# A change to a kernel

A Trainium2 kernel in Tile for eight cores. Each change is traced through the code before it is run; then its result is given, and at the end why.

## The inputs

From the reference program:

~~~python
D_MODEL = 1024
BATCH = 1
SEQ = 1024
DEPTH = 2
GRID_W = 64
N_MIXERS = 2
NA_HEADS = 16
NA_HEAD_DIM = D_MODEL // NA_HEADS
NA_KH = 8
NA_KW = 16
DA_HEADS = 8
DA_HEAD_DIM = D_MODEL // (2 * DA_HEADS)
Q_BLOCK = 128
T5_BUCKETS = 32
T5_MAX_DIST = 128
D_FF = 2816
CONV_WIDTH = 3
PLE_DIM = 256
N_NORMS = 5
N_A_LAYERS = (DEPTH + 1) // 2
N_B_LAYERS = DEPTH // 2
EPS = 1e-6
kernel_name = "hybrid_natten_diffattn_convglu_encoder"
_drawn_inputs = setup_float32
def setup_float32(seed: int = 0) -> dict:
    key = jax.random.key(0)
    ks = jax.random.split(key, 20)
    f32 = jnp.float32
    D, F = D_MODEL, D_FF
    nrm = lambda k, s: jax.random.normal(k, s, f32)
    return {
        'x': nrm(ks[0], (BATCH, SEQ, D)),
        'p': nrm(ks[1], (DEPTH, BATCH, SEQ, PLE_DIM)),
        'norm_g': 1.0 + 0.05 * nrm(ks[2], (DEPTH, N_NORMS, D)),
        'na_w_qkv': nrm(ks[3], (N_A_LAYERS, D, 3 * D)) * D ** -0.5,
        'na_rpb': 0.1 * nrm(ks[4], (N_A_LAYERS, NA_HEADS, 2 * NA_KH - 1, 2 * NA_KW - 1)),
        'na_w_o': nrm(ks[5], (N_A_LAYERS, D, D)) * D ** -0.5,
        'da_w_qkv': nrm(ks[6], (N_B_LAYERS, D, 3 * D)) * D ** -0.5,
        'da_lambda': 0.1 * nrm(ks[7], (N_B_LAYERS, 4, DA_HEAD_DIM)),
        'da_subln_g': 1.0 + 0.05 * nrm(ks[8], (N_B_LAYERS, 2 * DA_HEAD_DIM)),
        'da_w_o': nrm(ks[9], (N_B_LAYERS, D, D)) * D ** -0.5,
        't5_table': 0.1 * nrm(ks[10], (T5_BUCKETS, DA_HEADS)),
        'ffn_w_in': nrm(ks[11], (DEPTH, D, 2 * F)) * D ** -0.5,
        'ffn_conv_w': nrm(ks[12], (DEPTH, CONV_WIDTH, F)) * CONV_WIDTH ** -0.5,
        'ffn_conv_b': 0.02 * nrm(ks[13], (DEPTH, F)),
        'ffn_w_out': nrm(ks[14], (DEPTH, F, D)) * F ** -0.5,
        'ple_w_gate': nrm(ks[15], (DEPTH, D, D)) * D ** -0.5,
        'ple_w_proj': nrm(ks[16], (DEPTH, PLE_DIM, D)) * PLE_DIM ** -0.5,
    }
def setup_float32(seed=0):
    import zlib
    import numpy as np
    out = dict(_drawn_inputs(seed))
    spreads = {}
    factors = {'t5_table': 3.679, 'ffn_conv_b': 3.834}
    for name, (base, spread) in spreads.items():
        noise = np.random.default_rng([zlib.crc32(name.encode()), seed]).standard_normal(out[name].shape)
        drawn = base * np.exp(spread * noise) if base else spread * noise
        out[name] = __import__('jax').numpy.asarray(drawn.astype(out[name].dtype))
    for name, factor in factors.items():
        out[name] = (out[name] * factor).astype(out[name].dtype)
    return out
def setup_inputs():
    return {k: jnp.asarray(v).astype(jnp.bfloat16) for k, v in setup_float32(0).items()}
~~~

## The kernel

This version passes the check below. Parts that the changes do not touch are left out, as marked.

~~~python
from contextlib import ExitStack
import numpy as np
from concourse import bass, mybir
from concourse.libnrt import PhysicalAddress, get_dma_mask_from_physical
BF = mybir.dt.bfloat16
F32 = mybir.dt.float32
A = mybir.AluOpType
AF = mybir.ActivationFunctionType
GROUP = [list(range(8))]
D = 1024
NCH = 11
EPS = 1e-6
LAMBDA_INIT = 0.8 - 0.6 * float(np.exp(-0.3))
NEG = -1.0e30
T5_RUNS = [(-1023, 15), (-90, 14), (-63, 13), (-45, 12), (-31, 11), (-22, 10), (-15, 9), (-11, 8), (-7, 7),
           (-6, 6), (-5, 5), (-4, 4), (-3, 3), (-2, 2), (-1, 1), (0, 0), (1, 17), (2, 18), (3, 19), (4, 20),
           (5, 21), (6, 22), (7, 23), (8, 24), (12, 25), (16, 26), (23, 27), (32, 28), (46, 29), (64, 30), (91, 31)]
def input_shard_spec():
    c8 = ("core_a", "core_b", "hbm")
    return {
        "p": (None, None, c8, None),
        "na_rpb": (None, c8, None, None),
        "t5_table": (None, c8),
        "ffn_conv_w": (None, None, "hbm"),
        "ffn_conv_b": (None, "hbm"),
        "ffn_w_out": (None, "hbm", None),
    }
def _np_bf16(a):
    import ml_dtypes
    return np.asarray(a, dtype=np.float32).astype(ml_dtypes.bfloat16)
def _onehot():
    oh = np.zeros((32, 2048), np.float32)
    ends = [r for r, _ in T5_RUNS[1:]] + [1024]
    for (s, b), e in zip(T5_RUNS, ends):
        oh[b, s + 1023:e + 1023] = 1.0
    return oh
def _mask():
    qc = 63 - np.arange(64)
    cs = np.clip(qc - 8, 0, 48)
    kc = np.arange(64)
    ok = (kc[None] >= cs[:, None]) & (kc[None] < cs[:, None] + 16)
    m = np.where(ok, 0.0, NEG).astype(np.float32)
    return np.concatenate([m, m], 0)
def kernel(tc, ins, outs):
    nc = tc.nc
    pid = nc.partition_id()
# ... lines 47 to 49 left out
    x_d = ins["x"]
    identity_d = nc.inline_tensor(_np_bf16(np.eye(128)), name="c_ident")
# ... lines 52 to 54 left out
    rpb_s = nc.dram_tensor("rpb_s", [1, 1088], BF)
    t5_s = nc.dram_tensor("t5_s", [1, 2304], BF)
    with ExitStack() as es:
        cp = es.enter_context(tc.sbuf_pool(name="const", bufs=1))
# ... lines 59 to 63 left out
        xall = b16.tile([128, 8, 1024], BF, name="xall", tag="b16")
        wqkv0 = cp.tile([128, 8, 3, 128], BF, name="wqkv0")
        wqkv1 = cp.tile([128, 8, 3, 128], BF, name="wqkv1")
        ident = cp.tile([128, 128], BF, name="ident")
        flip = cp.tile([128, 128], BF, name="flip")
        mask = cp.tile([128, 64], BF, name="mask")
        prm = [cp.tile([128, 128], BF, name=f"prm{l}") for l in range(2)]
        zero = cp.tile([1, 96], BF, name="zero")
        neghalf = cp.tile([128, 8], F32, name="neghalf")
        def load_prm(l, eng):
            eng.dma_start(out=prm[l][88:128, :], in_=ins["norm_g"][l].rearrange("n (k p) -> (n k) p", p=128))
            eng.dma_start(out=prm[l][0:33, :], in_=ins["ffn_conv_w"][l].rearrange("t (j p) -> (t j) p", p=128))
            eng.dma_start(out=prm[l][33:44, :], in_=ins["ffn_conv_b"][l].rearrange("(j p) -> j p", p=128))
        def load_qkv(w, src, j):
            nc.sync.dma_start(out=w[:, :, j, :],
                              in_=src[0, :, bass.ds(pid * 128 + j * 1024, 128)].rearrange("(k p) c -> p k c", p=128))
        nc.gpsimd.memset(zero[:], 0.0)
        for l in range(2):
            nc.gpsimd.memset(prm[l][:], 0.0)
        nc.gpsimd.memset(neghalf[:], -0.5)
        for t in range(2):
            nc.sync.dma_start(out=xall[:, t, :], in_=x_d[0, t * 128:(t + 1) * 128, :])
        nc.scalar.dma_start(out=rpb_s[0, 64:994], in_=ins["na_rpb"][0].rearrange("h r c -> (h r c)"))
        nc.scalar.dma_start(out=rpb_s[:, 0:64], in_=zero[:, 0:64])
        nc.scalar.dma_start(out=rpb_s[:, 994:1088], in_=zero[:, 0:94])
        nc.scalar.dma_start(out=ident[:], in_=identity_d[:, :])
        load_qkv(wqkv0, ins["na_w_qkv"], 1)
        for t in range(2, 4):
            nc.sync.dma_start(out=xall[:, t, :], in_=x_d[0, t * 128:(t + 1) * 128, :])
        load_prm(0, nc.sync)
        load_qkv(wqkv0, ins["na_w_qkv"], 0)
        nc.sync.dma_start(out=mask[:], in_=mask_d[:, :])
        tg = [wk.tile([128, 468], BF, name=f"tg{h}", tag="wT") for h in range(2)]
        te = cp.tile([128, 2, 14, 64], BF, name="te", tag="te")
        ti = [cp.tile([128, 9, 64], BF, name=f"ti{h}") for h in range(2)]
        for h in range(2):
            for rho in range(2):
                src = bass.AP(tensor=rpb_s, offset=(h * 15 + 1 - rho) * 31 + 16, ap=[[1, 64], [1, 467]])
                nc.sync.dma_start(out=tg[h][(1 - rho) * 64:(2 - rho) * 64, 0:467], in_=src)
        load_qkv(wqkv0, ins["na_w_qkv"], 2)
        for t in range(4, 8):
            nc.sync.dma_start(out=xall[:, t, :], in_=x_d[0, t * 128:(t + 1) * 128, :])
        nc.sync.dma_start(out=flip[:], in_=flip_d[:, :])
        def make_table(h):
            a = tg[h][:, 0:64]
            win = bass.AP(tensor=a.tensor, offset=a.offset, ap=[list(a.ap[0]), [31, 14], [1, 64]])
            nc.gpsimd.tensor_tensor(out=te[:, h], in0=win,
                                    in1=mask[:].unsqueeze(1).to_broadcast([128, 14, 64]), op=A.add)
        def make_table2(h):
            nc.gpsimd.tensor_copy(ti[h][:], te[:, h, 2:11, :])
            nc.gpsimd.memset(ti[h][64:128, 8, :], NEG)
            nc.gpsimd.memset(ti[h][0:64, 0, :], NEG)
        xres = ap_.tile([128, 1024], BF, name="xres", tag="xres")
        gb = [[None, None], [None, None]]
        def load_gb(l):
            for i, n in enumerate((1, 3)):
                g = cp.tile([128, 1024], BF, name=f"gb{l}{i}", tag=f"gb{i}")
                nc.sync.dma_start(out=g[:], in_=ins["norm_g"][l, n:n + 1, :].to_broadcast([128, 1024]))
                gb[l][i] = g
        def load_big(src):
            ts = []
            for q in range(4):
                t = wp.tile([128, 2, 1024], BF, name="wff", tag="wff")
                nc.sync.dma_start(out=t[:], in_=src[256 * q:256 * (q + 1), :].rearrange("(k p) c -> p k c", p=128))
                ts.append(t)
            return ts
        def load_win(l, cols):
            t = wp.tile([128, 8, 256], BF, name="wff", tag="wff")
            at = 0
            for c0, n in cols:
                nc.sync.dma_start(out=t[:, :, at:at + n],
                                  in_=ins["ffn_w_in"][l, :, bass.ds(par * 1408 + c0, n)]
                                  .rearrange("(k p) c -> p k c", p=128))
                at += n
            return t
        def load_wout(l, g):
            n = 2 if g < 5 else 1
            t = wp.tile([128, 2, 1024], BF, name="wff", tag="wff")
            nc.sync.dma_start(out=t[:, 0:n, :], in_=ins["ffn_w_out"][l, 256 * g:256 * g + 128 * n, :]
                              .rearrange("(k p) c -> p k c", p=128))
            return t
        def load_tail1(l, wo_src):
            w = {}
            w["wo"] = load_big(wo_src)
            w["proj"] = wp.tile([128, 2, 1024], BF, name="wff", tag="wff")
            nc.sync.dma_start(out=w["proj"][:], in_=ins["ple_w_proj"][l].rearrange("(k p) c -> p k c", p=128))
            w["p"] = cp.tile([128, 256], BF, name=f"p{l}", tag="p")
            nc.sync.dma_start(out=w["p"][:], in_=ins["p"][l, 0])
            val, gate = {}, {}
            for kind, g in (("v", 0), ("v", 1), ("v", 2), ("g", 0), ("g", 1), ("v", 3), ("g", 2), ("v", 4), ("g", 3),
                            ("g", 4)):
                t = load_win(l, [((2816 if kind == "v" else 0) + 256 * g, 256)])
                for i in range(2):
                    (val if kind == "v" else gate)[2 * g + i] = t[:, :, i * 128:(i + 1) * 128]
            t = load_win(l, [(1280, 128), (2816 + 1280, 128)])
            gate[10], val[10] = t[:, :, 0:128], t[:, :, 128:256]
            w["val"], w["gate"] = val, gate
            return w
        def load_tail2(l, w):
            w["out"] = [load_wout(l, g) for g in range(6)]
            w["plegate"] = load_big(ins["ple_w_gate"][l])
        W0 = load_tail1(0, ins["na_w_o"][0])
        nc.sync.dma_start(out=xres[:], in_=x_d[0, bass.ds(pid * 128, 128), :])
        load_gb(0)
        for j in range(3):
            load_qkv(wqkv1, ins["da_w_qkv"], j)
        load_prm(1, nc.sync)
        t5 = cp.tile([128, 4], BF, name="t5")
        nc.gpsimd.memset(t5[:], 0.0)
        oh = cp.tile([128, 512], BF, name="oh")
        for q in range(4):
            nc.sync.dma_start(out=t5[32 * q:32 * q + 32, q:q + 1], in_=ins["t5_table"][:, :])
            nc.sync.dma_start(out=oh[32 * q:32 * q + 32, :], in_=onehot_d[:, 512 * q:512 * q + 512])
        lam = cp.tile([128, 4, 64], BF, name="lam")
        nc.sync.dma_start(out=lam[:], in_=ins["da_lambda"].rearrange("o a d -> o (a d)").to_broadcast([128, 256]))
        sg = cp.tile([128, 1], BF, name="sg")
        nc.sync.dma_start(out=sg[:], in_=ins["da_subln_g"].rearrange("o d -> d o"))
        S32 = 1.0 / 32.0
        def sq_act(src, acc, scale=S32):
            n = src.shape[-1]
            jk = wk.tile([128, 1024], BF, name="jkA", tag="jkA", bufs=1)
            nc.scalar.activation(jk[:, 0:n], src, AF.Square, scale=scale, accum_out=acc)
        def sq_dve(src, acc, scale, init):
            n = src.shape[-1]
            jk = ap_.tile([128, 1024], BF, name="jkD", tag="pp")
            nc.vector.tensor_tensor_reduce(out=jk[:, 0:n], in0=src, in1=src, scale=scale, scalar=init,
                                           op0=A.mult, op1=A.add, accum_out=acc)
        def pow_sum(a, b):
            w = a.shape[-1]
            s = st.tile([128, w], F32, name="psum_", tag=f"psum{w}")
            nc.gpsimd.tensor_tensor(out=s[:], in0=a, in1=b, op=A.add)
            r = st.tile([128, w], F32, name="prs", tag=f"prs{w}")
            nc.gpsimd.tensor_tensor(out=r[:], in0=s[:], in1=neghalf[:, 0:w], op=A.pow)
            return r
        def pow_eps(a, eps):
            w = a.shape[-1]
            s = st.tile([128, w], F32, name="psum_", tag=f"psum{w}")
            nc.gpsimd.tensor_scalar(out=s[:], in0=a, scalar1=eps, scalar2=None, op0=A.add)
            r = st.tile([128, w], F32, name="prs", tag=f"prs{w}")
            nc.gpsimd.tensor_tensor(out=r[:], in0=s[:], in1=neghalf[:, 0:w], op=A.pow)
            return r
        prmT = []
        def make_prm(l, pt):
            nc.tensor.transpose(pt[:, 0:128], prm[l][:], ident[:])
            t = cp.tile([128, 128], F32, name=f"prmT{l}")
            nc.vector.tensor_copy(t[:], pt[:, 0:128])
            prmT.append(t)
        def gcols(l, n, k, m=1):
            return prmT[l][:, 88 + n * 8 + k:88 + n * 8 + k + m]
        def hilo(r, w):
            hi = st.tile([128, w], BF, name="hi", tag=f"hi{w}")
            nc.vector.tensor_copy(hi[:], r)
            lo = st.tile([128, w], BF, name="lo", tag=f"lo{w}")
            nc.vector.tensor_tensor(out=lo[:], in0=r, in1=hi[:], op=A.subtract)
            return hi, lo
        def spread(dst, hi, lo, w):
            for t in range(w):
                for n, x in enumerate((hi, lo)):
                    nc.tensor.matmul(dst[:, t, :], lhsT=x[:, t:t + 1].to_broadcast([128, 128]), rhs=ident[:],
                                     start=(n == 0), stop=(n == 1))
        def rev(ap):
            return ap.rearrange("p (c j) -> p c j", j=128)[:, :, ::-1]
        def evac_q(dst, pq, rb):
            nc.vector.scalar_tensor_tensor(out=dst.rearrange("p (c j) -> p c j", j=128), in0=rev(pq), scalar=0.125,
                                           in1=rev(rb), op0=A.mult, op1=A.mult)
        QT = ap_.tile([128, 1024], BF, name="QT", tag="QT")
        KT = ap_.tile([128, 1024], BF, name="KT", tag="KT")
        V = ap_.tile([128, 8, 128], BF, name="V", tag="V")
        hT = b16.tile([128, 8, 1024], BF, name="hT", tag="b16")
        osend = ap_.tile([128, 8, 128], BF, name="osend0", tag="osend")
        class Nat:
            def __init__(self, c, tiles):
                self.c, self.tiles = c, tiles
                if c < 2:
                    self.r0, self.nr, self.joff = 0, 8, 6 - 2 * c
                elif c >= 6:
                    self.r0, self.nr, self.joff = 8, 8, 14 - 2 * c
                else:
                    self.r0, self.nr, self.joff = 2 * c - 4, 9, None
                self.nk, self.k0 = self.nr * 64, self.r0 * 64
                self.E, self.PT = [None, None], [None, None]
                self.sm = st.tile([128, 2], F32, name="sm", tag="sm2")
            def scores(self):
                c, nk, k0 = self.c, self.nk, self.k0
                self.S = [self.tiles("S") for _ in range(2)]
                for n0 in range(0, nk, 512):
                    n1 = min(nk, n0 + 512)
                    for h in range(2):
                        nc.tensor.matmul(self.S[h][:, n0:n1], lhsT=QT[h * 64:(h + 1) * 64, c * 128:(c + 1) * 128],
                                         rhs=KT[h * 64:(h + 1) * 64, k0 + n0:k0 + n1], start=True, stop=True)
            def soft(self, h):
                nk = self.nk
                bias = ti[h][:] if self.joff is None else te[:, h, self.joff:self.joff + 8, :]
                sb = wk.tile([128, 576], F32, name="sb", tag="sb1")
                nm = st.tile([128, 1], F32, name="nm", tag="nm")
                nc.vector.tensor_tensor_reduce(out=sb[:, 0:nk], in0=self.S[h][:, 0:nk],
                                               in1=bias.rearrange("p r c -> p (r c)"), scale=-1.0, scalar=3.0e38,
                                               op0=A.add, op1=A.min, accum_out=nm[:])
                E = wk.tile([128, 576], BF, name="E", tag="E", bufs=2)
                nc.scalar.activation(E[:, 0:nk], sb[:, 0:nk], AF.Exp, bias=nm[:], scale=-1.0,
                                     accum_out=self.sm[:, h:h + 1])
                self.E[h] = E
            def turn(self, h, cpy):
                nk, E = self.nk, self.E[h]
                pt = self.tiles("pt")
                PT = wk.tile([128, 5, 128], BF, name="PT", tag="PT")
# ... lines 270 to 278 left out
            def values(self):
# ... lines 280 to 282 left out
                for h in range(2):
                    PT = self.PT[h]
# ... lines 285 to 291 left out
                rr = st.tile([128, 2], F32, name="rr", tag="rr")
                nc.vector.reciprocal(out=rr[:], in_=self.sm[:])
                o = wk.tile([128, 128], BF, name="o", tag="o")
# ... lines 295 to 299 left out
        with tc.psum_pool(name="psA", bufs=2, reuse_waits="tile") as ps:
            def trt(name="tr"):
                return ps.tile([128, 512], BF, name=name, tag="tr", bufs=2)
            def ft(name="f"):
                return ps.tile([128, 512], F32, name=name, tag="f", bufs=6)
            def tilesA(kind):
                return trt() if kind == "pt" else ft()
            make_prm(0, trt())
            rs, pks = [], []
            def squares(half):
                ss = st.tile([128, 4], F32, name="ss", tag="ss4")
                return ss
            def evac(k, half, pt):
                dst = hT[:, k, half * 512:(half + 1) * 512]
                if k % 2 == 0:
                    nc.scalar.activation(dst, pt[:], AF.Copy, scale=gcols(0, 0, k))
                else:
                    nc.vector.tensor_scalar(out=dst, in0=pt[:], scalar1=gcols(0, 0, k), scalar2=None, op0=A.mult)
            def turn_x(half, ks):
                for k in ks:
                    pt = trt()
                    for t4 in range(4):
                        nc.tensor.transpose(pt[:, t4 * 128:(t4 + 1) * 128],
                                            xall[:, half * 4 + t4, k * 128:(k + 1) * 128], ident[:])
                    evac(k, half, pt)
            def proj(half, j):
                sl = slice(half * 512, (half + 1) * 512)
                p = ft()
                for k in range(8):
                    nc.tensor.matmul(p[:], lhsT=wqkv0[:, k, j, :], rhs=hT[:, k, sl], start=(k == 0), stop=(k == 7))
                return p
            def projv(half):
                pv = ft()
                for t4 in range(4):
                    t = half * 4 + t4
                    for k in range(8):
                        nc.tensor.matmul(pv[:, t4 * 128:(t4 + 1) * 128], lhsT=hT[:, k, t * 128:(t + 1) * 128],
                                         rhs=wqkv0[:, k, 2, :], start=(k == 0), stop=(k == 7))
                return pv
            def rnorm(half, ss):
                r = pow_eps(ss[:], EPS)
                hi, lo = hilo(r[:], 4)
                return r, hi, lo
            def spread_r(half, hi, lo):
                rb_p = ft()
                spread(rb_p[:].rearrange("p (t q) -> p t q", t=4), hi, lo, 4)
                rb = wk.tile([128, 512], F32, name="rb", tag="t2")
                nc.scalar.copy(rb[:], rb_p[:])
                return rb
            def evac_v(half, pv, r):
                for t4 in range(4):
                    nc.scalar.activation(V[:, half * 4 + t4, :], pv[:, t4 * 128:(t4 + 1) * 128], AF.Copy,
                                         scale=r[:, t4:t4 + 1])
            ss = st.tile([128, 4], F32, name="ss", tag="ss4")
            sq_act(xall[:, 0, :], ss[:, 0:1])
            sq_dve(xall[:, 1, :], ss[:, 1:2], 1.0 / D, 0.0)
            sq_act(xall[:, 2, :], ss[:, 2:3])
            turn_x(0, range(8))
            sq_dve(xall[:, 3, :], ss[:, 3:4], 1.0 / D, 0.0)
            r, hi, lo = rnorm(0, ss)
            make_table(0)
            make_table(1)
            pk = proj(0, 1)
            pq = proj(0, 0)
            rb = spread_r(0, hi, lo)
            nc.vector.tensor_tensor(out=KT[:, 0:512], in0=pk[:], in1=rb[:], op=A.mult)
            evac_q(QT[:, 0:512], pq[:], rb[:])
            pv = projv(0)
            evac_v(0, pv, r)
            ss = st.tile([128, 4], F32, name="ss", tag="ss4")
# ... lines 370 to 398 left out
        with tc.psum_pool(name="psB", bufs=2, reuse_waits="tile") as ps:
            def tilesB(kind):
                if kind == "S":
                    return ps.tile([128, 576], F32, name="S", tag="S")
                if kind == "pt":
                    return ps.tile([128, 640], BF, name="pt", tag="pt")
                return ps.tile([128, 256], F32, name="po", tag="po")
# ... lines 406 to 409 left out
            for c in range(3, 9):
# ... lines 411 to 420 left out
                cur = nxt
        def a2a(cc, sem, osend, orecv):
            inc = cc.remote_dma_broadcast_einops(orecv[:], osend[:], remote_sem=sem, rearrange="R p S f -> S p R f")
            cc.wait_inc(sem, inc, acquire=[orecv[:]])
        def swap(cc, sem, dst, src):
            for arm in tc.SwitchCoreId([mybir.EngineType.Pool], n=128):
                phys = arm.pa.phys
                pa = PhysicalAddress.from_phys(phys ^ 1)
                cc.remote_dma(dst, src, remote_sem=sem, pid=pa.pnc, routing_id=pa.rid,
                              dma_engine_mask=get_dma_mask_from_physical(phys, phys ^ 1))
            cc.wait_inc(sem, 16, acquire=[dst])
        def gather(cc, sem, dst, src):
            inc = cc.remote_dma_broadcast_einops(dst, src, remote_sem=sem, repeat="R p f -> S p R f")
            cc.wait_inc(sem, inc, acquire=[dst])
        def recv_bufs(l):
            b = {}
            b["o"] = ap_.tile([128, 8, 128], BF, name=f"orecv{l}", tag="orecv")
            b["h2"] = ap_.tile([128, 8, 130], BF, name=f"h2P{l}", tag="h2P")
            b["y"] = [ap_.tile([128, 512], BF, name=f"yr{l}{n}", tag=f"yr{n}") for n in range(2)]
            b["every"] = ap_.tile([128, 10, 16], BF, name=f"every{l}")
            nc.gpsimd.memset(b["every"][:], 0.0)
            return b, [b["o"][:], b["h2"][:], b["y"][0][:], b["y"][1][:], b["every"][:]]
        TT = cp.tile([128, 1920], BF, name="TT", tag="te")
        lamn = cp.tile([128, 1], F32, name="lamn")
        subg = cp.tile([128, 1], F32, name="subg")
        def layer1_prep(pt, y):
            make_prm(1, pt)
            brow = cp.tile([128, 4, 4], BF, name="brow")
# ... lines 449 to 454 left out
            sl_ = st.tile([128, 2], F32, name="sl", tag="sl")
            lj = wk.tile([128, 64], F32, name="lj", tag="lj", bufs=1)
# ... lines 457 to 459 left out
            el = st.tile([128, 2], F32, name="el", tag="el")
# ... lines 461 to 464 left out
        class Tail:
            def __init__(self, l, W, osend, res, cc, sems, B, ps):
                self.l, self.W, self.osend, self.res = l, W, osend, res
                self.cc, self.sems, self.B, self.ps = cc, sems, B, ps
            def a(self, name="a"):
                return self.ps.tile([128, 512], F32, name=name, tag="a", bufs=3)
            def b(self, name="b"):
                return self.ps.tile([128, 512], F32, name=name, tag="b", bufs=3)
            def tr(self, name="tr"):
                return self.ps.tile([128, 1024], BF, name=name, tag="tr", bufs=2)
            def ppart(self):
                W = self.W
                pT = wk.tile([128, 2, 128], BF, name="pT", tag="pT", bufs=1)
# ... lines 478 to 481 left out
                pp = ap_.tile([128, 1024], BF, name="pp", tag="pp")
# ... lines 483 to 486 left out
                        nc.tensor.matmul(y[:], lhsT=pT[:, k, :], rhs=W["proj"][:, k, n * 512:(n + 1) * 512],
                                         start=(k == 0), stop=(k == 1))
                    nc.scalar.activation(pp[:, n * 512:(n + 1) * 512], y[:], AF.Copy, scale=0.5)
            def norm_first(self, y, g):
                self.tmp = wk.tile([128, 1024], F32, name="tmp", tag="sb1")
                self.ss = st.tile([128, 2], F32, name="ssn", tag="ssn")
                sq_act(y[:], self.ss[:, 0:1])
                self.sse = st.tile([128, 1], F32, name="sse", tag="sse")
                nc.gpsimd.tensor_scalar(out=self.sse[:], in0=self.ss[:, 0:1], scalar1=EPS, scalar2=None, op0=A.add)
                nc.vector.tensor_tensor(out=self.tmp[:, 0:512], in0=y[:], in1=g[:, 0:512], op=A.mult)
            def norm_second(self, y, g):
                sq_act(y[:], self.ss[:, 1:2])
                nc.vector.tensor_tensor(out=self.tmp[:, 512:1024], in0=y[:], in1=g[:, 512:1024], op=A.mult)
                return pow_sum(self.sse[:], self.ss[:, 1:2])
            def add(self, outt, r, res, n):
                s = slice(n * 512, (n + 1) * 512)
                nc.vector.scalar_tensor_tensor(out=outt[:, s], in0=self.tmp[:, s], scalar=r[:], in1=res[:, s],
                                               op0=A.mult, op1=A.add)
            def project(self):
# ... lines 506 to 508 left out
                hO = ap_.tile([128, 8, 130], BF, name=f"h2O{l}", tag="h2O")
                nc.gpsimd.memset(hO[:, :, 0:1], 0.0)
                nc.gpsimd.memset(hO[:, :, 129:130], 0.0)
                x1 = ap_.tile([128, 1024], F32, name=f"x1{l}", tag=("xA", "xB")[l])
# ... lines 513 to 522 left out
                ss = st.tile([128, 2], F32, name="ssx", tag="ssx")
                sse = st.tile([128, 1], F32, name="sse", tag="sse")
# ... lines 525 to 530 left out
                h = wk.tile([128, 1024], BF, name="hn", tag="h", bufs=4)
                pts = [self.tr(), self.tr()]
                for n in range(2):
# ... lines 534 to 538 left out
                    self.evac4(pts[n], l, 2, n, lambda k, m: hO[:, k:k + m, 1:129])
            def evac4(self, pt, l, norm, n, dst):
                k = n * 4
                for i in range(2):
                    nc.scalar.activation(dst(k + i, 1), pt[:, i * 128:(i + 1) * 128].unsqueeze(1), AF.Copy,
                                         scale=gcols(l, norm, k + i))
                nc.vector.tensor_tensor(out=dst(k + 2, 2), in0=pt[:, 256:512].rearrange("p (k t) -> p k t", k=2),
                                        in1=gcols(l, norm, k + 2, 2).unsqueeze(2).to_broadcast([128, 2, 128]),
                                        op=A.mult)
            def share(self):
                l, hO, hP, every = self.l, self.hO, self.B["h2"], self.B["every"]
                edges = ap_.tile([128, 16], BF, name=f"edges{l}")
                ev = edges[:].rearrange("p (k e) -> p k e", e=2)
                swap(self.cc, self.sems[1], hP[:], hO[:])
                nc.vector.tensor_copy(ev[:, :, 0:1], hO[:, :, 1:2])
                nc.vector.tensor_copy(ev[:, :, 1:2], hO[:, :, 128:129])
                inc = self.cc.remote_dma_broadcast_einops(every[:, 1:9, :], edges[:], remote_sem=self.sems[2],
                                                          repeat="R p f -> S p R f")
                self.cc.wait_inc(self.sems[2], inc, acquire=[every[:]])
                evv = every[:].rearrange("p s (k e) -> p s k e", e=2)
                for h, c in ((hO, pid), (hP, mate)):
                    nc.vector.tensor_copy(h[:, :, 0:1],
                                          evv[:, bass.ds(c, 1), :, 1:2].rearrange("p s k e -> p (s k) e"))
                    nc.vector.tensor_copy(h[:, :, 129:130],
                                          evv[:, bass.ds(c + 2, 1), :, 0:1].rearrange("p s k e -> p (s k) e"))
            def ffn(self):
# ... lines 565 to 567 left out
                def do_val(g, sides):
                    if g not in vals:
                        vals[g] = self.a("pv")
                    v = vals[g][:].rearrange("p (i s t) -> p i s t", i=2, s=2)
                    for i in range(2 if g < 5 else 1):
                        for s in sides:
                            for k in range(8):
                                nc.tensor.matmul(v[:, i, s, :], lhsT=W["val"][2 * g + i][:, k, :],
                                                 rhs=(hO, hP)[s][:, k, 1:129], start=(k == 0), stop=(k == 7))
                gv = ap_.tile([128, NCH, 2, 128], BF, name="gv", tag="gv")
                P = prmT[l]
# ... lines 579 to 581 left out
                load_tail2(l, W)
                for g in range(6):
                    if g < 3:
                        do_val(g, (1,))
                    n = 2 if g < 5 else 1
                    t2 = wk.tile([128, 2, 2, 128], F32, name="t2", tag="t2")
                    for i in range(n):
# ... lines 589 to 592 left out
                                nc.tensor.matmul(pg[:, s, :], lhsT=W["gate"][j][:, k, :], rhs=(hO, hP)[s][:, k, :],
                                                 start=(k == 0), stop=(k == 7))
                        t0 = wk.tile([128, 2, 128], F32, name="t0", tag="t0")
                        nc.scalar.activation(t0[:], pg[:, :, 1:129], AF.Identity, scale=P[:, 11 + j:12 + j],
                                             bias=P[:, 33 + j:34 + j])
                        t1 = wk.tile([128, 2, 128], F32, name="t1", tag="t1")
# ... lines 599 to 602 left out
                    ge = wk.tile([128, 2, 2, 128], BF, name="ge", tag="ge")
# ... lines 604 to 608 left out
                def wout(py, s, n, stop):
                    for j in range(NCH):
                        nc.tensor.matmul(py[:], lhsT=gv[:, j, s, :],
                                         rhs=W["out"][j // 2][:, j % 2, n * 512:(n + 1) * 512],
                                         start=(j == 0), stop=(stop and j == NCH - 1))
                xh = ap_.tile([128, 1024], F32, name=f"xh{l}", tag="xC")
                nc.vector.tensor_tensor(out=xh[:], in0=x1[:], in1=self.pp[:], op=A.add)
                ys = [ap_.tile([128, 512], BF, name=f"ys{l}{n}", tag=f"ys{n}") for n in range(2)]
# ... lines 617 to 629 left out
                xb = wk.tile([128, 1024], BF, name="xb", tag="h", bufs=4)
                h4T = ap_.tile([128, 8, 128], BF, name=f"h4T{l}", tag="hkT")
                x2p = ap_.tile([128, 1024], F32, name=f"x2{l}", tag=("xB", "xA")[l])
                pts = [self.tr(), self.tr()]
                ss = st.tile([128, 2], F32, name="ssx", tag="ssx")
                sse = st.tile([128, 1], F32, name="sse", tag="sse")
# ... lines 636 to 649 left out
            def ple(self, q, h4T, r4, x2p, dst):
                s = slice(q * 256, (q + 1) * 256)
                y = self.b("yg")
                for k in range(8):
                    nc.tensor.matmul(y[:, 0:256], lhsT=h4T[:, k, :], rhs=self.W["plegate"][k // 2][:, k % 2, s],
                                     start=(k == 0), stop=(k == 7))
                th = wk.tile([128, 256], BF, name="th", tag="t0")
                nc.scalar.activation(th[:], y[:, 0:256], AF.Tanh, scale=r4[:])
                u = wk.tile([128, 256], BF, name="u", tag="t1")
                nc.vector.tensor_tensor(out=u[:], in0=th[:], in1=self.pp[:, s], op=A.mult)
                nc.vector.tensor_tensor(out=dst, in0=u[:], in1=x2p[:, s], op=A.add)
                return u
        osend1 = ap_.tile([128, 8, 128], BF, name="osend1", tag="osend")
        QT1 = ap_.tile([128, 1024], BF, name="QT1", tag="QT")
        KT1 = ap_.tile([128, 1024], BF, name="KT1", tag="KT")
        V1 = ap_.tile([128, 8, 128], BF, name="V1", tag="V")
        h1T = ap_.tile([128, 8, 128], BF, name="h1T")
        B0, sh0 = recv_bufs(0)
        with tc.psum_pool(name="psT0", bufs=1, reuse_waits="tile") as ps:
            with tc.collective(replica_groups=GROUP, shared_outs=sh0, sems=5) as cc:
                T = Tail(0, W0, osend, xres, cc, cc.sems, B0, ps)
# ... lines 671 to 674 left out
            xg = b16.tile([128, 4, 8, 256], BF, name="xg", tag="b16")
            fin = b16.tile([128, 4, 8, 256], BF, name="fin", tag="b16")
            rg3 = ap_.tile([128, 8, 1], F32, name="rg")
# ... lines 678 to 681 left out
            xb3 = wk.tile([128, 1024], BF, name="xb3", tag="h", bufs=4)
            x3 = ap_.tile([128, 1024], F32, name="x30", tag="xA")
            ss4 = st.tile([128, 4], F32, name="ssq", tag="ss4")
# ... lines 685 to 698 left out
            st1 = st.tile([128, 1], F32, name="st1", tag="st1")
            nc.vector.tensor_reduce(out=st1[:], in_=ss4[:], axis=mybir.AxisListType.X, op=A.add)
            rown = pow_eps(st1[:], EPS)
            gather(cc, cc.sems[4], rg3[:], rown[:])
            W1 = load_tail1(1, ins["da_w_o"][0])
            load_gb(1)
            pq = [T.a("pq") for _ in range(2)]
            pk = [T.b("pk") for _ in range(2)]
            pv = [T.a("pv0"), T.b("pv1")]
            for q in range(4):
# ... lines 709 to 715 left out
                if q == 3:
                    hi, lo = hilo(rg, 8)
                    rb1 = wk.tile([128, 1024], F32, name="rb1", tag="sb1")
                    for half in range(2):
                        rbp = T.ps.tile([128, 512], F32, name="rbp", tag="tr", bufs=2)
# ... lines 721 to 736 left out
        with tc.psum_pool(name="psI", bufs=1, reuse_waits="tile") as ps:
            class Dif:
                def __init__(self, i):
                    self.i = i
                    self.E, self.dg, self.sm = [None, None], [None, None], [None, None]
                def scores(self):
                    i = self.i
                    self.S = [ps.tile([128, 1024], F32, name="S", tag="S", bufs=2) for _ in range(2)]
                    for n in range(2):
                        for m in range(2):
                            nc.tensor.matmul(self.S[m][:, n * 512:(n + 1) * 512],
                                             lhsT=QT1[m * 64:(m + 1) * 64, i * 128:(i + 1) * 128],
                                             rhs=KT1[m * 64:(m + 1) * 64, n * 512:(n + 1) * 512], start=True,
                                             stop=True)
                def mx(self, m):
                    i = self.i
                    self.sb = wk.tile([128, 1024], F32, name="sb1", tag="sb1")
                    self.nm = st.tile([128, 1], F32, name="nm", tag="nm")
                    nc.vector.tensor_tensor_reduce(out=self.sb[:], in0=self.S[m][:],
                                                   in1=TT[:, 896 - 128 * i:1920 - 128 * i], scale=-1.0, scalar=3.0e38,
                                                   op0=A.add, op1=A.min, accum_out=self.nm[:])
                def exp(self, m):
                    e = wk.tile([128, 1024], BF, name="e", tag="h", bufs=4)
                    sm = st.tile([128, 1], F32, name="sm", tag="sm")
                    nc.scalar.activation(e[:], self.sb[:], AF.Exp, bias=self.nm[:], scale=-1.0, accum_out=sm[:])
                    self.E[m], self.sm[m] = e, sm
                def diag(self, m):
                    r = st.tile([128, 1], F32, name="r", tag="r")
                    nc.vector.reciprocal(out=r[:], in_=self.sm[m][:])
                    d = wk.tile([128, 128], BF, name="d", tag="d", bufs=4)
                    if m == 0:
                        nc.gpsimd.tensor_scalar(out=d[:], in0=flip[:], scalar1=r[:], scalar2=None, op0=A.mult)
                    else:
                        nc.gpsimd.tensor_scalar(out=d[:], in0=flip[:], scalar1=r[:], scalar2=lamn[:], op0=A.mult,
                                                op1=A.mult)
                    self.dg[m] = d
                def combine(self):
                    pw = ps.tile([128, 8, 128], F32, name="pw", tag="pw")
                    for j in range(8):
                        for m in range(2):
                            nc.tensor.matmul(pw[:, j, :], lhsT=self.E[m][:, j * 128:(j + 1) * 128],
                                             rhs=self.dg[m][:], start=(m == 0), stop=(m == 1))
                    self.wT = wk.tile([128, 8, 128], BF, name="wT", tag="wT")
                    nc.scalar.copy(self.wT[:], pw[:])
                def values(self):
                    self.po = ps.tile([128, 128], F32, name="po", tag="po")
                    for j in range(8):
                        nc.tensor.matmul(self.po[:], lhsT=self.wT[:, j, :], rhs=V1[:, j, :], start=(j == 0),
                                         stop=(j == 7))
                    ss = st.tile([128, 1], F32, name="sso", tag="sso")
                    sq_act(self.po[:], ss[:], float(128 ** -0.5))
                    self.r = pow_eps(ss[:], EPS)
                def send(self):
                    o = wk.tile([128, 128], BF, name="o", tag="o")
                    nc.vector.tensor_scalar(out=o[:], in0=self.po[:], scalar1=self.r[:], scalar2=None, op0=A.mult)
                    pot = ps.tile([128, 128], BF, name="pot", tag="pot")
                    nc.tensor.transpose(pot[:], o[:], ident[:])
                    nc.vector.tensor_scalar(out=osend1[:, self.i, :], in0=pot[:], scalar1=subg[:], scalar2=None,
                                            op0=A.mult)
# ... lines 796 to 813 left out
        with tc.psum_pool(name="psT1", bufs=1, reuse_waits="tile") as ps:
            T = Tail(1, W1, osend1, x3, cc, cc.sems[5:10], B1, ps)
            T.project()
            h4T, r4, x2p = T.ffn()
            xf = ap_.tile([128, 1024], BF, name="xf", tag="xres")
            for q in range(4):
                s = slice(q * 256, (q + 1) * 256)
                T.ple(q, h4T, r4, x2p, xf[:, s])
                gather(cc, cc.sems[10 + q], fin[:, q], xf[:, s])
                nc.sync.dma_start(out=out[0].rearrange("(r p) f -> p r f", p=128)[:, :, s], in_=fin[:, q])
            es_cc.close()
~~~

## The check

Each version is built for the chip and then run in the instruction-level simulator with its race detector on. The run must end, and the outputs must be finite and agree with the reference within bounds. A version can fail by a data race, a semaphore race, a deadlock, NaN or inf, wrong values, a read of memory that it has not written, or a refusal by the build. The simulator fills memory that was never written with NaN and refuses most reads of bytes that still belong to an earlier tile. Tile gives a tile its slot at its first write; tiles of one tag take their slots in the order in which the code first writes them, while other ready work may be reordered; a deadlock over slots is found when the kernel is built.

## Change 1, to the kernel above

~~~diff
--- before.py
+++ after.py
@@ -1,7 +1,7 @@
 from contextlib import ExitStack
 import numpy as np
 from concourse import bass, mybir
-from concourse.libnrt import PhysicalAddress, get_dma_mask_from_physical
+from concourse.libnrt import PhysicalAddress, get_dma_mask_from_physical, logical_to_physical_core_id
 BF = mybir.dt.bfloat16
 F32 = mybir.dt.float32
 A = mybir.AluOpType
@@ -68,7 +68,6 @@
         flip = cp.tile([128, 128], BF, name="flip")
         mask = cp.tile([128, 64], BF, name="mask")
         prm = [cp.tile([128, 128], BF, name=f"prm{l}") for l in range(2)]
-        zero = cp.tile([1, 96], BF, name="zero")
         neghalf = cp.tile([128, 8], F32, name="neghalf")
         def load_prm(l, eng):
             eng.dma_start(out=prm[l][88:128, :], in_=ins["norm_g"][l].rearrange("n (k p) -> (n k) p", p=128))
@@ -77,21 +76,21 @@
         def load_qkv(w, src, j):
             nc.sync.dma_start(out=w[:, :, j, :],
                               in_=src[0, :, bass.ds(pid * 128 + j * 1024, 128)].rearrange("(k p) c -> p k c", p=128))
-        nc.gpsimd.memset(zero[:], 0.0)
+        wz = cp.tile([128, 128], BF, name="wz")
+        nc.vector.memset(wz[:], 0.0)
         for l in range(2):
             nc.gpsimd.memset(prm[l][:], 0.0)
         nc.gpsimd.memset(neghalf[:], -0.5)
-        for t in range(2):
+        for t in range(4):
             nc.sync.dma_start(out=xall[:, t, :], in_=x_d[0, t * 128:(t + 1) * 128, :])
+        nc.scalar.dma_start(out=ident[:], in_=identity_d[:, :])
+        load_prm(0, nc.scalar)
+        load_qkv(wqkv0, ins["na_w_qkv"], 1)
         nc.scalar.dma_start(out=rpb_s[0, 64:994], in_=ins["na_rpb"][0].rearrange("h r c -> (h r c)"))
-        nc.scalar.dma_start(out=rpb_s[:, 0:64], in_=zero[:, 0:64])
-        nc.scalar.dma_start(out=rpb_s[:, 994:1088], in_=zero[:, 0:94])
-        nc.scalar.dma_start(out=ident[:], in_=identity_d[:, :])
-        load_qkv(wqkv0, ins["na_w_qkv"], 1)
-        for t in range(2, 4):
-            nc.sync.dma_start(out=xall[:, t, :], in_=x_d[0, t * 128:(t + 1) * 128, :])
-        load_prm(0, nc.sync)
+        nc.gpsimd.dma_start(out=rpb_s[:, 0:64], in_=wz[0:1, 0:64])
+        nc.gpsimd.dma_start(out=rpb_s[:, 994:1088], in_=wz[0:1, 0:94])
         load_qkv(wqkv0, ins["na_w_qkv"], 0)
+        load_qkv(wqkv0, ins["na_w_qkv"], 2)
         nc.sync.dma_start(out=mask[:], in_=mask_d[:, :])
         tg = [wk.tile([128, 468], BF, name=f"tg{h}", tag="wT") for h in range(2)]
         te = cp.tile([128, 2, 14, 64], BF, name="te", tag="te")
@@ -100,7 +99,6 @@
             for rho in range(2):
                 src = bass.AP(tensor=rpb_s, offset=(h * 15 + 1 - rho) * 31 + 16, ap=[[1, 64], [1, 467]])
                 nc.sync.dma_start(out=tg[h][(1 - rho) * 64:(2 - rho) * 64, 0:467], in_=src)
-        load_qkv(wqkv0, ins["na_w_qkv"], 2)
         for t in range(4, 8):
             nc.sync.dma_start(out=xall[:, t, :], in_=x_d[0, t * 128:(t + 1) * 128, :])
         nc.sync.dma_start(out=flip[:], in_=flip_d[:, :])
@@ -120,15 +118,17 @@
                 g = cp.tile([128, 1024], BF, name=f"gb{l}{i}", tag=f"gb{i}")
                 nc.sync.dma_start(out=g[:], in_=ins["norm_g"][l, n:n + 1, :].to_broadcast([128, 1024]))
                 gb[l][i] = g
-        def load_big(src):
+        def load_big(src, after=None):
             ts = []
             for q in range(4):
                 t = wp.tile([128, 2, 1024], BF, name="wff", tag="wff")
+                hold(t, after)
                 nc.sync.dma_start(out=t[:], in_=src[256 * q:256 * (q + 1), :].rearrange("(k p) c -> p k c", p=128))
                 ts.append(t)
             return ts
-        def load_win(l, cols):
+        def load_win(l, cols, after=None):
             t = wp.tile([128, 8, 256], BF, name="wff", tag="wff")
+            hold(t, after)
             at = 0
             for c0, n in cols:
                 nc.sync.dma_start(out=t[:, :, at:at + n],
@@ -136,33 +136,39 @@
                                   .rearrange("(k p) c -> p k c", p=128))
                 at += n
             return t
-        def load_wout(l, g):
+        def load_wout(l, g, after=None):
             n = 2 if g < 5 else 1
             t = wp.tile([128, 2, 1024], BF, name="wff", tag="wff")
+            hold(t, after)
             nc.sync.dma_start(out=t[:, 0:n, :], in_=ins["ffn_w_out"][l, 256 * g:256 * g + 128 * n, :]
                               .rearrange("(k p) c -> p k c", p=128))
             return t
+        ORDER = (("v", 0), ("v", 1), ("v", 2), ("g", 0), ("g", 1), ("v", 3), ("g", 2), ("v", 4), ("g", 3), ("g", 4))
         def load_tail1(l, wo_src):
-            w = {}
+            w = {"val": {}, "gate": {}}
             w["wo"] = load_big(wo_src)
             w["proj"] = wp.tile([128, 2, 1024], BF, name="wff", tag="wff")
             nc.sync.dma_start(out=w["proj"][:], in_=ins["ple_w_proj"][l].rearrange("(k p) c -> p k c", p=128))
             w["p"] = cp.tile([128, 256], BF, name=f"p{l}", tag="p")
             nc.sync.dma_start(out=w["p"][:], in_=ins["p"][l, 0])
-            val, gate = {}, {}
-            for kind, g in (("v", 0), ("v", 1), ("v", 2), ("g", 0), ("g", 1), ("v", 3), ("g", 2), ("v", 4), ("g", 3),
-                            ("g", 4)):
-                t = load_win(l, [((2816 if kind == "v" else 0) + 256 * g, 256)])
+            return w
+        def load_in(l, w, lo, hi, after=None):
+            for kind, g in (ORDER + (("x", 5),))[lo:hi]:
+                if kind == "x":
+                    t = load_win(l, [(1280, 128), (2816 + 1280, 128)], after)
+                    w["gate"][10], w["val"][10] = t[:, :, 0:128], t[:, :, 128:256]
+                    continue
+                t = load_win(l, [((2816 if kind == "v" else 0) + 256 * g, 256)], after)
                 for i in range(2):
-                    (val if kind == "v" else gate)[2 * g + i] = t[:, :, i * 128:(i + 1) * 128]
-            t = load_win(l, [(1280, 128), (2816 + 1280, 128)])
-            gate[10], val[10] = t[:, :, 0:128], t[:, :, 128:256]
-            w["val"], w["gate"] = val, gate
-            return w
-        def load_tail2(l, w):
-            w["out"] = [load_wout(l, g) for g in range(6)]
+                    w["val" if kind == "v" else "gate"][2 * g + i] = t[:, :, i * 128:(i + 1) * 128]
+        def hold(t, after):
+            if after is not None:
+                nc.gpsimd.tensor_copy(t[0:1, 0, 0:1], after)
+        def load_tail2(l, w, after):
+            w["out"] = [load_wout(l, g, after) for g in range(6)]
             w["plegate"] = load_big(ins["ple_w_gate"][l])
         W0 = load_tail1(0, ins["na_w_o"][0])
+        load_in(0, W0, 0, 11)
         nc.sync.dma_start(out=xres[:], in_=x_d[0, bass.ds(pid * 128, 128), :])
         load_gb(0)
         for j in range(3):
@@ -231,6 +237,10 @@
         V = ap_.tile([128, 8, 128], BF, name="V", tag="V")
         hT = b16.tile([128, 8, 1024], BF, name="hT", tag="b16")
         osend = ap_.tile([128, 8, 128], BF, name="osend0", tag="osend")
+        def warm(p, n):
+            for _ in range(n):
+                tc.keep_in_program_order(nc.tensor.matmul(p[:, 0:512], lhsT=wz[:], rhs=wz[:].unsqueeze(1).to_broadcast([128, 4, 128]), start=True,
+                                                          stop=True))
         class Nat:
             def __init__(self, c, tiles):
                 self.c, self.tiles = c, tiles
@@ -304,6 +314,7 @@
                 return ps.tile([128, 512], F32, name=name, tag="f", bufs=6)
             def tilesA(kind):
                 return trt() if kind == "pt" else ft()
+            warm(ft(), 8)
             make_prm(0, trt())
             rs, pks = [], []
             def squares(half):
@@ -356,10 +367,10 @@
             sq_act(xall[:, 2, :], ss[:, 2:3])
             turn_x(0, range(8))
             sq_dve(xall[:, 3, :], ss[:, 3:4], 1.0 / D, 0.0)
+            pk = proj(0, 1)
             r, hi, lo = rnorm(0, ss)
             make_table(0)
             make_table(1)
-            pk = proj(0, 1)
             pq = proj(0, 0)
             rb = spread_r(0, hi, lo)
             nc.vector.tensor_tensor(out=KT[:, 0:512], in0=pk[:], in1=rb[:], op=A.mult)
@@ -432,6 +443,19 @@
         def gather(cc, sem, dst, src):
             inc = cc.remote_dma_broadcast_einops(dst, src, remote_sem=sem, repeat="R p f -> S p R f")
             cc.wait_inc(sem, inc, acquire=[dst])
+        def to_rank0(cc, sem, dst, src):
+            for arm in tc.SwitchCoreId([mybir.EngineType.Pool], n=256):
+                rank = arm.logical % 8
+                phys = arm.pa.phys
+                to = logical_to_physical_core_id(arm.logical - rank, arm.node_id_4, trn_type="TRN2")
+                pa = PhysicalAddress.from_phys(to)
+                cc.remote_dma(dst(rank), src, remote_sem=sem, pid=pa.pnc, routing_id=pa.rid,
+                              dma_engine_mask=get_dma_mask_from_physical(phys, to))
+                if rank == 0:
+                    n = sum(bin(get_dma_mask_from_physical(logical_to_physical_core_id(arm.logical + r, arm.node_id_4,
+                                                                                       trn_type="TRN2"), to)).count("1")
+                            for r in range(8))
+                    cc.wait_inc(sem, n, acquire=[dst(r) for r in range(8)])
         def recv_bufs(l):
             b = {}
             b["o"] = ap_.tile([128, 8, 128], BF, name=f"orecv{l}", tag="orecv")
@@ -579,7 +603,10 @@
                 for g in range(3):
                     do_val(g, (0,))
                 self.share()
-                load_tail2(l, W)
+                load_tail2(l, W, hP[0:1, 0, 1:2])
+                if l == 0:
+                    W1.update(load_tail1(1, ins["da_w_o"][0]))
+                    load_in(1, W1, 0, 3)
                 for g in range(6):
                     if g < 3:
                         do_val(g, (1,))
@@ -664,6 +691,7 @@
         KT1 = ap_.tile([128, 1024], BF, name="KT1", tag="KT")
         V1 = ap_.tile([128, 8, 128], BF, name="V1", tag="V")
         h1T = ap_.tile([128, 8, 128], BF, name="h1T")
+        W1 = {}
         B0, sh0 = recv_bufs(0)
         with tc.psum_pool(name="psT0", bufs=1, reuse_waits="tile") as ps:
             with tc.collective(replica_groups=GROUP, shared_outs=sh0, sems=5) as cc:
@@ -700,7 +728,7 @@
             nc.vector.tensor_reduce(out=st1[:], in_=ss4[:], axis=mybir.AxisListType.X, op=A.add)
             rown = pow_eps(st1[:], EPS)
             gather(cc, cc.sems[4], rg3[:], rown[:])
-            W1 = load_tail1(1, ins["da_w_o"][0])
+            load_in(1, W1, 3, 11, rg[0:1, 0:1])
             load_gb(1)
             pq = [T.a("pq") for _ in range(2)]
             pk = [T.b("pk") for _ in range(2)]
@@ -819,6 +847,6 @@
             for q in range(4):
                 s = slice(q * 256, (q + 1) * 256)
                 T.ple(q, h4T, r4, x2p, xf[:, s])
-                gather(cc, cc.sems[10 + q], fin[:, q], xf[:, s])
+                to_rank0(cc, cc.sems[10 + q], lambda r, q=q: fin[:, q, r, :], xf[:, s])
                 nc.sync.dma_start(out=out[0].rearrange("(r p) f -> p r f", p=128)[:, :, s], in_=fin[:, q])
             es_cc.close()
~~~

### Trace

1. Hunks in order.
 - Import of `logical_to_physical_core_id`.
 - `zero` goes; `wz` [128,128] BF, zeroed on Vector, replaces it.
 - Head loads reordered; `rpb_s` edges now come from `wz` on the gpsimd queue; `load_prm(0)` moves to scalar.
 - `hold` writes one element of a `wff` tile before its DMA.
 - `load_tail1` splits, with `load_in` taking slices of 11 loads.
 - `warm` adds 8 matmuls into one `f` tile.
 - `proj(0, 1)` moves ahead of `rnorm`.
 - `to_rank0` replaces the final `gather` into `fin`, sems 10 to 13.
 - `load_tail2` gets `hP[0:1, 0, 1:2]`; part of W1 loads inside layer 0's `ffn`; the rest is held on `rg[0:1, 0:1]`.

2. Zero source. `nc.vector.memset(wz[:], 0.0)` precedes both `nc.gpsimd.dma_start(out=rpb_s...)`. Columns 0:64, 64:994 and 994:1088 cover all 1088. The last `tg` row for h=1, rho=0 starts at (15+1)*31+16=512 and reaches 512+63+466=1041, inside 1088. Do two writer queues leave the `tg` read unordered? The reads still name `rpb_s`, and Tile derives the waits for their overlap with all three writers. No printed use of `zero` remains; lines left out are not guessed at.

3. `load_prm(0, nc.scalar)` writes rows 88:128, 0:33 and 33:44 after the gpsimd memset of the same tile, so the overlap is a tracked write after write. `make_prm` reads afterwards. Moving `load_qkv(...,2)` earlier only changes queue order; its reader `projv` follows.

4. `warm(ft(), 8)`: lhsT is [128,128]; rhs is 128 by 4*128=512 through a zero step; output is 512 fp32 = 2 KiB, one bank. Each has `start=True, stop=True`. The Trainium skill's PSUM page says a first matmul clears the bits and overwrites, so nothing accumulates. `wz` is fully written, hence finite. The tile has no reader, and tag `f` has six buffers. Next comes `pk`, then `pq`, `rb_p`, `pv`, in the former order. This part closes.

5. `pk = proj(0, 1)` before `rnorm(0, ss)`: it needs `hT` from `turn_x(0, range(8))` and `wqkv0` slice 1, both already issued. `rnorm` uses Pool and Vector only. No circular need arises.

6. `load_in` by hand: `ORDER` has 10 entries, plus `("x", 5)` gives 11. Layer 0 takes [0:11]. Layer 1 takes [0:3] = v0, v1, v2, then [3:11] = g0 through the x pair. All 11 values and gates get keys 0 to 10. `W1 = {}` is bound before Tail runs; `W1.update` shares the inner dictionaries, so the later `load_in` fills the same ones that `Tail(1, W1, ...)` sees.

7. `hold`: `nc.gpsimd.tensor_copy(t[0:1, 0, 0:1], after)` is 1x1 to 1x1, SBUF to SBUF, legal for Pool. The DMA then overwrites that element in full, for `load_wout` with n=1 as well, since element 0 lies in half 0. `hP` column 1 is received payload, and `wait_inc(sem, 16, acquire=[dst])` in `swap` precedes it. `rg` is already used as an 8-wide operand in `hilo(rg, 8)`, after the gather.

8. Can the Pool hold stall for ever? Number the tiles: W0 0-15, out 16-21, plegate 22-25, W1 wo/proj 26-30, W1 in 31-41. With 16 slots, out[5] waits for tile 5 (v0), freed by `do_val(0, (1,))` on PE. That needs only `hP`, already received. Tile 41 waits for tile 25, plegate, freed by layer 0's `ple`, which precedes it. With fewer slots tile 41 could wait on layer 1's `wo`, while `diag` needs Pool. The slot count is in the omitted lines 59 to 63, so nothing is concluded. The tag `p` reload waits for `ppart`'s reads, which do not need layer 1 data.

9. The new sender `to_rank0`. Run rank 0: it sends `xf[:, s]` to `fin[:, q, 0, :]` on itself and waits for n, the sum of eight mask populations. Run rank 3: it sends to `fin[:, q, 3, :]` on rank 0. Rank 7 does likewise with index 7. The eight [128,256] blocks fill `fin[:, q]` on rank 0. Is n right? It sums the masks passed by the eight senders, consistent with one increment per engine; `swap` waits for 16. How `remote_dma` counts is unsupported by any printed line, so this stays open. Semaphores 10+q are distinct per q, so one q cannot satisfy another's wait.

10. Now the reader: `nc.sync.dma_start(out=out[0]..., in_=fin[:, q])` stands outside the switch and executes on all cores. On ranks 1 to 7, who writes `fin`? Formerly `gather` used `"R p f -> S p R f"`, filling every rank. Now the destination is always `logical_to_physical_core_id(arm.logical - rank, ...)`, so no printed instruction writes `fin` on ranks 1 to 7, not even their own block. The only `wait_inc` with `acquire=[dst(r) ...]` is under `if rank == 0`.

11. What do those bytes hold? `fin` is a `b16` tile of 4*8*256*2 = 16 KiB, the same size as `xall` (8*1024*2 = 16 KiB) and `hT`, and shares their tag. On rank 3, trip q=0, the DMA reads 8*256 elements per partition that belong to an earlier `b16` tile or were never written; q=3 does the same. There is no local wait to hold the DMA back. A fill in lines left out, such as 678 to 681 or 796 to 813, would be a rescue, and no printed line shows one. Those ranks' `out` is also wrong if it is compared.

12. Arms: `n=256` against 128 in `swap` widens the switch; whether ids above 127 resolve is not shown. No failure is claimed.

13. Weighing. The early reorder, `hold`, `warm` and the W1 split close apart from the unseen slot count. The read of `fin` on ranks 1 to 7 has no printed writer, and it occurs on every schedule. The forecast is that the simulator refuses that read as unwritten or stale. The remaining doubt is an unseen initialisation, or a check that disregards the other ranks.

Verdict before the run: it reads memory that it has not written, or goes out of bounds (chance of passing: 45 in 100).

### Result

The version read memory that it had not written, or went out of bounds.

~~~text
concourse.bass_interp.WorkerFailure: Worker process crashed during simulation: 2 (exit code 1), 3 (exit code 1), 4 (exit code 1)
Worker 2 raised RuntimeError: Attempt to read data for sbuf tensor fin_2037 (id: 275) accessed memory that's potentially conflicting with
- hT_227 (line 238, id: 48)
(The other workers' errors are in this exception's `raised`, and on stderr.)
~~~

## Trying a fix

Steps 10 and 11 found this: worker 2 reads `fin_2037` (id 275) in the final store, where `hT_227` (line 238, id 48) last held the `b16` bytes. Only rank 0 receives and acquires blocks, so the store belongs in its arm, on Pool, the engine that the switch names.

~~~diff
--- before.py
+++ after.py
@@ -444,5 +444,5 @@
             inc = cc.remote_dma_broadcast_einops(dst, src, remote_sem=sem, repeat="R p f -> S p R f")
             cc.wait_inc(sem, inc, acquire=[dst])
-        def to_rank0(cc, sem, dst, src):
+        def to_rank0(cc, sem, dst, src, store):
             for arm in tc.SwitchCoreId([mybir.EngineType.Pool], n=256):
                 rank = arm.logical % 8
@@ -457,4 +457,5 @@
                             for r in range(8))
                     cc.wait_inc(sem, n, acquire=[dst(r) for r in range(8)])
+                    store()
         def recv_bufs(l):
             b = {}
@@ -848,5 +849,6 @@
                 s = slice(q * 256, (q + 1) * 256)
                 T.ple(q, h4T, r4, x2p, xf[:, s])
-                to_rank0(cc, cc.sems[10 + q], lambda r, q=q: fin[:, q, r, :], xf[:, s])
-                nc.sync.dma_start(out=out[0].rearrange("(r p) f -> p r f", p=128)[:, :, s], in_=fin[:, q])
+                to_rank0(cc, cc.sems[10 + q], lambda r, q=q: fin[:, q, r, :], xf[:, s],
+                         lambda q=q, s=s: nc.gpsimd.dma_start(
+                             out=out[0].rearrange("(r p) f -> p r f", p=128)[:, :, s], in_=fin[:, q]))
             es_cc.close()
~~~

Ranks 1 to 7 no longer read `fin`; rank 0 reads it inside the arm, after that arm's count over all eight blocks. Pool may wait there, but the peers send without waiting for rank 0's store. The risks are a comparison of `out` on the other ranks, which now stays unwritten, and the count `n`, whose mask sum no printed line confirms. They leave roughly even odds. Chance of passing: 56 in 100.

The patched version passed the check.

The run confirms that the store belongs to rank 0 and that the check accepts `out` unwritten elsewhere; it does not test the count `n` on a chip, where the patched version was not run. The patch cures the fault. It gives up the `nc.sync` queue for these stores, so Pool may hold a later send behind one. A store on `nc.sync` under a rank 0 condition after the join is another place to mend.

## Why change 1 failed

A read after the join waits for the largest count over the arms, and the join pads the other arms up to it, so on ranks 1 to 7 that wait passes with no data landed. Before the change, `gather` filled and acquired the buffer on every core. The check's text gives the refusal. By the code, a chip's ranks 1 to 7 would store bytes other than the result into `out` (not run).

The trace in hindsight. The forecast was right. Steps 10 and 11 decided it. One sentence of step 11 is false: "There is no local wait to hold the DMA back." The store does wait for the count announced in the rank 0 arm, but on the other ranks the join's padding meets that wait, so the step's conclusion stands. Step 11 also allowed for an unseen fill, which the message rules out on worker 2, and for a comparison of the other ranks' `out`, which the check does not make, since the patched version leaves it unwritten there and passes. The doubts on n in step 9 and on `n=256` in step 12 are settled for the simulator, since the patched version keeps the send, the count and the number of arms. So is step 8's stall, whose lines the patch leaves alone.

To carry over. When a broadcast to all cores becomes a send to one, check every later read of the destination buffer and confirm that each core that runs it still receives the data or fills the buffer in another way.
